# A change to a kernel

A Trainium2 kernel in raw Bass. Each change is traced through the code before it is run; then its result is given, and at the end why.

## The inputs

From the reference program:

~~~python
D_MODEL = 1024
BATCH = 1
SEQ = 512
DEPTH = 2
DEC_BATCH = 1
DEC_SEQ = 32
PAST_LEN = 1024
CHUNK = 64
KEY_BLOCK = 16
N_AB = (DEPTH + 1) // 2
N_C = DEPTH // 2
D_A = D_MODEL
P_A = 64
H_A = D_A // P_A
N_A = 128
G_A = 2
CONV_K = 4
CONV_DIM_A = D_A + 2 * G_A * N_A
H_B = 4
DK_B = D_MODEL // 2 // H_B
DV_B = D_MODEL // H_B
GLA_LOWRANK = 16
GLA_GATE_NORM = 16.0
HGRN_EXPAND = 128
H_C = D_MODEL // HGRN_EXPAND
DK_C = HGRN_EXPAND
DV_C = D_MODEL // H_C
D_C = H_C * DK_C
D_FF = 2816
EPS = 1e-6
TINY = 1e-30
IN_AB = D_A + CONV_DIM_A + H_A + 2 * H_B * DK_B + 2 * H_B * DV_B + GLA_LOWRANK
IN_C = 2 * D_C + 2 * H_C * DV_C
F32 = jnp.float32
kernel_name = 'hybrid_ssd_gla_hgrn2_macaron_stream'
~~~

The reference program's inputs, by name, type and shape:

~~~text
x_prompt: float32 [1, 512, 1024]
x_sample: float32 [1, 32, 1024]
state_ssm: float32 [1, 1, 16, 64, 128]
state_conv: float32 [1, 1, 3, 1536]
state_gla: float32 [1, 1, 4, 128, 256]
state_hgrn: float32 [1, 1, 8, 128, 128]
norm_ffn1: float32 [2, 1024]
ffn1_w_gu: float32 [2, 1024, 5632]
ffn1_w_down: float32 [2, 2816, 1024]
norm_mix: float32 [2, 1024]
ab_w_in: float32 [1, 1024, 5664]
ssm_conv_w: float32 [1, 4, 1536]
ssm_conv_b: float32 [1, 1536]
ssm_dt_bias: float32 [1, 16]
ssm_a_log: float32 [1, 16]
ssm_d: float32 [1, 16]
ssm_norm_w: float32 [1, 1024]
gla_w_gk: float32 [1, 16, 512]
gla_b_gk: float32 [1, 512]
gla_norm_w: float32 [1, 256]
ab_w_out: float32 [1, 2048, 1024]
c_w_in: float32 [1, 1024, 4096]
hgrn_lb_logits: float32 [1, 1024]
hgrn_norm_w: float32 [1, 128]
c_w_out: float32 [1, 1024, 1024]
norm_ffn2: float32 [2, 1024]
ffn2_w_gu: float32 [2, 1024, 5632]
ffn2_w_down: float32 [2, 2816, 1024]
norm_final: float32 [1024]
~~~

## The kernel

This version passes the check below. Parts that the changes do not touch are left out, as marked.

~~~python
from contextlib import ExitStack
import concourse.bass as bass
from concourse import mybir
F = mybir.dt.float32
FR = mybir.dt.float32r
I32 = mybir.dt.int32
ALU = mybir.AluOpType
ACT = mybir.ActivationFunctionType
ds = bass.ds
P = 128
D = 1024
KT = D // P
TP, TS = 512, 32
T = TP + TS
HT = T // 2
FRONT = 288
REST = T - FRONT
CH = 128
NC = TP // CH
# ... lines 20 to 22 left out
GROUPS = [(0, 8), (8, 6), (14, 8)]
PLAIN = 4
PAIRS = FT - PLAIN
KR = 8
# ... lines 27 to 31 left out
CREDIT = 4
# ... lines 33 to 35 left out
V_F1, V_MIX, V_F2, V_FIN, V_CW, V_CB, V_SN = 0, 16, 32, 48, 56, 104, 116
V_GN, V_HN, V_BG, V_LB = 128, 130, 131, 135
NV = 143
NORM_COL = [V_F1, V_MIX, V_F2, V_F1 + 8, V_MIX + 8, V_F2 + 8, V_FIN]
CONV = [8, 9, 10, 11] + list(range(KT))
# ... lines 41 to 46 stand in the diff
    phases, rows = [], []
    def phase(name, n, k):
        phases.append((name, len(rows), n, k))
        rows.extend([k] * n)
    def ffn(tag):
        phase(f"{tag}_up", 2 * PLAIN, KT)
        for g, (_, nf) in enumerate(GROUPS):
            phase(f"{tag}_down{g}", KT, nf)
# ... lines 55 to 72 left out
def build(nc, a, o):
    phases, unit_rows = dense_plan()
    plan = {name: (u, n, k) for name, u, n, k in phases}
    with ExitStack() as ctx:
        def sem(name):
            return ctx.enter_context(nc.semaphore(name))
        def at(name, shape, offset, dt=F):
            return nc.alloc_sbuf_tensor_at(name, [P] + list(shape), dt, offset=offset)
# ... lines 81 to 88 left out
        H = place("H", [KT, T], w)
# ... lines 90 to 92 left out
        raw = [place(f"raw{s}", [KR, P], w) for s in range(4)]
        whi = [place(f"whi{s}", [KR, P], w, FR) for s in range(2)]
        wlo = [place(f"wlo{s}", [KR, P], w, FR) for s in range(2)]
        RS = place("RS", [T], w)
        LR = place("LR", [T], w)
        HSS = at("HSS", [D], w[0])
        SQ = place("SQ", [T], w)
        ACC = place("ACC", [T], w)
        SQ2 = LR
        assert 2 * T >= D
        ident = place("ident", [P], w)
        ones = place("ones", [P], w)
        vec = place("vec", [NV], w)
        cst = place("cst", [36], w)
        LB = place("LB", [4, KT], w)
        eps = place("eps", [1], w)
# ... lines 109 to 111 left out
        free = w[0]
# ... lines 113 to 118 left out
        SQX = place("SQX", [D], w)
        WIDE = place("WIDE", [5, P], w)
        w = [free]
        AB = place("AB", [2, 8, T], w, FR)
        AH, AL = AB[:, 0], AB[:, 1]
        late = w[0] + 2 * 7 * 4 * P * 4 - 9 * HT * 4
        WH, WL, WS = {}, {}, {}
        for b in (1, 0):
            WH[b] = place(f"WH{b}", [7, 4 * P], w, FR)
# ... lines 128 to 133 stand in the diff
        TG = place("TG", [2, T], w)
        AV = place("AV", [T], w)
        UR = place("UR", [HT], w)
        RT = place("RT", [T], w)
        US = place("US", [2, HT], w)
        YRS = place("YRS", [NC + 1], w)
        DH = at("DH", [HT], late)
        XN = at("XN", [HT], late + HT * 4)
        TF = at("TF", [3, HT], late + 2 * HT * 4)
        T3 = at("T3", [4, HT], free + 14 * T * 4)
        YF = at("YF", [2, T], tg_at)
        yout = at("yout", [NC + 1, D], xt_at)
# ... lines 146 to 206 left out
        GM = scan_memory("g_", keep_ab, 2)
# ... lines 208 to 210 left out
        GOB = at("GOB", [2, KT, T], GM["xl_at"], FR)
        GOH, GOL = GOB[:, 0], GOB[:, 1]
        assert GM["qw_at"] == GM["xl_at"] + KT * T * 4
        w = [free]
# ... lines 215 to 220 stand in the diff
        PDF = PD[:, :, :].rearrange("p b c -> p (b c)")
        def line(b):
            at0 = 1024 * (b % 2) + 512 - FRONT
            return PDF[:, at0:at0 + T]
        def pair(b):
            return line(b).rearrange("p (s t) -> p s t", s=2)
        def bank(s, which):
            if s % 2 == 0:
# ... lines 229 to 234 stand in the diff
                out.append((g, nf, [PAIRS * f + t - PLAIN for t in range(f0, f0 + nf) if t >= PLAIN]))
            return out
        def hidden_of(s):
# ... lines 238 to 278 left out
        S = {n: sem(n) for n in names}
# ... lines 280 to 282 left out
        y_stored = sem("y_stored")
        passed = {e: sem(f"waits_passed_{e}") for e in ("sp", "pe")}
        engines = {"sp": nc.sync, "act": nc.scalar, "dve": nc.vector, "pe": nc.tensor, "pool": nc.gpsimd}
        def hold(e, s, value):
            engines[e].wait_ge(s, value)
            if not isinstance(value, int):
                engines[e].sem_inc(passed[e], 1)
# ... lines 290 to 300 left out
        def _(sp):
# ... lines 302 to 312 left out
            def first_loads():
# ... lines 314 to 321 left out
                sp.dma_start(xin[0:TS, NC, :], a["x_sample"].rearrange("b t d -> (b t) d")).then_inc(x_landed[4], 16)
# ... lines 323 to 339 left out
            def ffn(f, gu, down, start=0):
# ... lines 341 to 353 left out
                for g, nf, ss in groups(f):
                    f0 = GROUPS[g][0]
                    u0 = plan[f"{tag}_down{g}"][0]
                    for s in ss[1:]:
                        if s in ss[1:3]:
                            sp.wait_ge(S["lo_ready"], max(u for u in range(u0) if u % 4 // 2 == landing(s)) + 1 + CREDIT)
# ... lines 360 to 363 left out
                    for j in range(KT):
# ... lines 365 to 367 left out
                        load(u, u % 4, dn[:, :, j * P:(j + 1) * P], nf).then_inc(raw_landed[u % 4], 16)
# ... lines 369 to 384 left out
            sp.wait_ge(S["h_ready"], 2 * KT)
# ... lines 386 to 393 left out
            def decay_rows(j):
                if j:
                    sp.wait_ge(S["y_psum"], j)
                sp.dma_start(LM[:, :, :, :].rearrange("p e c t -> p e (c t)"),
                             cum_rows[2 * j:2 * j + 2, 0:TP].unsqueeze(0).broadcast_to([P, 2, TP])).then_inc(S["lm_landed"], 16)
# ... lines 399 to 404 left out
            for b in range(2 * KT):
                col = (COL_XBC, COL_Z)[b % 2] + b // 2 * P
                load(u0 + b, (u0 + b) % 4, win[:, :, col:col + P], KT).then_inc(raw_landed[(u0 + b) % 4], 16)
                if b == 1:
# ... lines 409 to 412 left out
                    sp.dma_start(LMS[0:TS, :, :], cum_rows[:, TP:T].unsqueeze(0).broadcast_to([TS, HA, TS])).then_inc(S["lms_landed"], 16)
# ... lines 414 to 441 left out
            columns("c_heads", lambda b, h: cin[:, :, ds(h * P + b * D, P)])
            for b in range(KT):
                u = plan["c_open"][0] + b if b <= OPEN else plan["c_rest"][0] + b - OPEN - 1
                k = KT - 1 if b < OPEN else KT
                load(u, u % 4, cout[:, 0:k, b * P:(b + 1) * P], k).then_inc(raw_landed[u % 4], 16)
                if b == OPEN:
# ... lines 448 to 454 stand in the diff
            sp.wait_ge(y_stored, 16 * (NC + 1))
            sp.wait_ge(S["sp_stored"], 16 * 13)
            sp.wait_ge(S["ss_stored"], 16 * 13)
        @block.gpsimd
        def _(pool):
            pool.sem_inc(S["lo_ready"], CREDIT)
            pool.memset(rows[:, :, :], 0.0).then_inc(S["consts_made"], 1)
            pool.memset(ident[:, :], 0.0)
            pool.memset(ones[:, :], 1.0)
            pool.memset(eps[:, :], EPS)
# ... lines 465 to 499 left out
            pool.wait_ge(S["unit_done"], plan["ab_heads"][0] + CREDIT)
# ... lines 501 to 505 left out
        def _(act):
            A = act.activation
            def logs_set():
                act.preload_act_table_set("natural_log_exp_and_others")
            def hi(ps, i, k):
# ... lines 511 to 518 stand in the diff
                def body(i, skip=False):
                    for b in range(min(4, n)):
                        if b or not skip:
                            hi(u0 + b + 2, i, k)
# ... lines 523 to 532 left out
            def x_high(e, m, turn, final=False):
                hold("act", S["h_ready"], turn + (e * KT + 1))
                if not final:
                    A(tile(XH, m), tile(H, m), ACT.Copy, scale=vec[:, ds(m + NORM_COL[e], 1)]).then_inc(S["xh_ready"], 1)
            def x_square(e, m, turn):
                hold("act", S["acc_done"], turn + (9 * e - 8))
                A(SQ[:, :], tile(H, m), ACT.Square).then_inc(S["sq_ready"], 1)
            def x_out(e, m, turn, final=False):
                x_high(e, m, turn, final)
                x_square(e, m, turn)
            def rms(e, name=None):
                logs_set()
                if e == 2:
                    act.wait_ge(S["late_rows"], 1)
                    A(LB[:, 1, :], LB[:, 0, :], ACT.Exp).then_inc(S["lb_exp"], 1)
# ... lines 548 to 552 left out
                A(RS[:, :], LR[:, :], ACT.Exp, scale=-0.5).then_inc(S["rs_ready"], 1)
# ... lines 554 to 604 left out
            def t3_highs(f):
                u0 = plan[FFNS[f][0] + "_up"][0]
                act.wait_ge(S["unit_done"], u0 + 2 * PLAIN + CREDIT)
# ... lines 608 to 610 left out
            def ffn(f, e, name=None, final=False, after_first=None):
                tag = FFNS[f][0]
                up0, n, _ = plan[f"{tag}_up"]
# ... lines 614 to 636 left out
                for g, nf, ss in groups(f):
# ... lines 638 to 643 left out
                    for s in ss:
# ... lines 645 to 657 left out
                        else:
                            hi(u0 + 1, 0, nf)
                            last_silu(len(GROUPS) * f + g, s)
                        if s == last - 1:
                            hi(u0, 0, nf)
                        if s + 2 <= last:
                            sum_hi(s + 2)
# ... lines 665 to 671 stand in the diff
                        if j < KT - 2 or closing:
                            hi(ahead, 0, unit_rows[ahead])
                        if not closing:
                            if j == 2:
# ... lines 676 to 679 left out
                                sum_hi(last + 1)
                            if j == 6:
                                plain_hi(last + 2)
                                diff_hi(last + 2)
# ... lines 684 to 713 stand in the diff
            act.dma_start(rows[0:16, 0, :], a["norm_ffn1"].rearrange("l (c p) -> (l c) p", p=P)).then_inc(S["first_rows"], 16)
            act.wait_ge(S["early_psum"], 1)
            A(vec[:, 0:16], PD[:, 2, 0:16], ACT.Copy)
            A(nvec[:, 0:16], PD[:, 2, 0:16], ACT.Copy, scale=-1.0)
            act.drain().then_inc(S["early_vec"], 1)
            def first_x(m):
                act.wait_ge(S["h_ready"], m + 1)
                A(XH[:, m, :], H[:, m, :], ACT.Copy, scale=vec[:, V_F1 + m:V_F1 + m + 1]).then_inc(S["xh_ready"], 1)
            def first_w(u):
                act.wait_ge(raw_landed[u], 16)
                A(whi[u][:, 0:KT, :], raw[u][:, 0:KT, :], ACT.Copy).then_inc(S["hi_ready"], 1)
# ... lines 725 to 749 left out
            A(RCOL[:, :], RCOL[:, :], ACT.Exp, scale=-0.5).then_inc(S["early_vec"], 1)
            hi(2, 0, KT)
            act.wait_ge(S["early_psum"], 2)
            A(RS[:, :], PM[:, 0:2, :].rearrange("p s t -> p (s t)")[:, 0:T], ACT.Copy).then_inc(S["rs_ready"], 1)
# ... lines 754 to 773 left out
            def dt_log():
                act.wait_ge(S["dt_plus"], 1)
                A(LG, U, ACT.Ln).then_inc(S["dt_exp"], 1)
            def first_tap(k):
                act.wait_ge(S["row_placed"], k + 1)
                act.drain()
                A(XLAST[:, 0:6 * NXT].rearrange("p (s r c) -> p c s r", s=2, r=3)[:, CONV[k], :, :],
                  XE[k % 2][:, TP:TP + 2 * (TS + 3)].rearrange("p (s r) -> p s r", s=2)[:, :, 0:3], ACT.Copy).then_inc(S["last_rows"], 1)
                A(CV[k % 2][:, :], XE[k % 2][:, 0:T + 3], ACT.Identity, scale=vec[:, V_CW + CONV[k]:V_CW + CONV[k] + 1],
                  bias=vec[:, V_CB + CONV[k]:V_CB + CONV[k] + 1]).then_inc(S["first_tap"], 1)
            def conv_silu(k):
# ... lines 785 to 787 left out
                A(dst[:, TP:T], CV[k % 2][:, TP + 3:T + 3], ACT.Silu).then_inc(S["xc_ready"], 1)
# ... lines 789 to 815 left out
            def decays(j):
                A(LM[:, :, :, :], LM[:, :, :, :], ACT.Exp, scale=-1.0).then_inc(S["lm_exp"], 1)
            def sample_decays():
                act.wait_ge(S["lms_ready"], 1)
                A(LMS[0:TS, :, :], LMS[0:TS, :, :], ACT.Exp).then_inc(S["lms_ready"], 1)
# ... lines 821 to 825 left out
            def spreads(j):
                act.wait_ge(S["ep_landed"], 32 * (j + 1))
                A(EP[:, :], EP[:, :], ACT.Exp).then_inc(S["ep_ready"], 1)
# ... lines 829 to 835 left out
            def square(j):
                act.wait_ge(S["y_gated"], j + 1)
                A(SQY[:, min(j % 4, 1), :], Y[:, j, :], ACT.Square).then_inc(S["y_squared"], 1)
            def y_rstd(g):
# ... lines 840 to 842 left out
                A(RY[:, :], RY[:, :], ACT.Exp, scale=-0.5).then_inc(S["y_rstd"], 1)
# ... lines 844 to 925 left out
            def heads(name, nh, m, g0, scale, t0):
# ... lines 927 to 941 left out
                def gate_logits(j):
                    absolute = m["kw"][:, j % 2, :]
                    act.wait_ge(S["gk_psum"], j + 1)
                    bias = vec[:, V_BG + j:V_BG + j + 1]
# ... lines 946 to 976 left out
                def end_decay(j):
                    for c in range(NC + 1):
                        t0, t1 = c * CH, (c + 1) * CH if c < NC else T
# ... lines 980 to 1114 left out
            def last_gla():
                weights, turned, far, near, copy_out, rstd, _, _ = heads("ab_heads", 4, GM, 0, 1.0 / 16.0, 0)
# ... lines 1117 to 1145 left out
            def last_hgrn():
# ... lines 1147 to 1165 left out
                def square(turn):
                    act.wait_ge(S["acc_done"], max(turn - 1, 0) + (9 * 5 - 8))
                    A((SQ, SQ2)[turn % 2][:, :], H[:, ORDER[turn], :], ACT.Square).then_inc(S["sq_ready"], 1)
# ... lines 1169 to 1191 left out
            run("ab_outo", lambda i, b: x_out(2, 4 * i + b, 4 * i + b))
# ... lines 1193 to 1197 left out
            ffn(3, 6, final=True)
        @block.vector
        def _(dve):
            TT, STT, TSC = dve.tensor_tensor, dve.scalar_tensor_tensor, dve.tensor_scalar
# ... lines 1202 to 1209 stand in the diff
                    if u < len(unit_rows):
                        lo(u)
                    return
                u = u0 + b + 2
                hold("dve", S["hi_ready"], 4 * i + (u + 1))
                TT(wlo[u % 2][:, 0:k, :], raw[u % 4][:, 0:k, :],
                   whi[u % 2][:, 0:k, :].bitcast(F), ALU.subtract).then_inc(S["lo_ready"], 1)
# ... lines 1217 to 1225 left out
            def run_low(name, evac, count):
                u0, n, _ = plan[name]
                for m in range(n):
                    dve.wait_ge(S["unit_done"], u0 + m + 1 + CREDIT)
                    evac(m, u0 + m, m % 2)
                    if m < count:
                        lo(u0 + m + 2)
            def x_low(e, m, turn):
                hold("dve", S["xh_ready"], turn + (e * KT + 1))
                STT(tile(XL, m), tile(H, m), vec[:, ds(m + NORM_COL[e], 1)], tile(XH, m).bitcast(F),
                    ALU.mult, ALU.subtract).then_inc(S["xl_ready"], 1)
            def sum_square(e, turn):
# ... lines 1238 to 1257 stand in the diff
            def scaled_residual(m, ps):
                TT(RT[:, :], line(ps), RS[:, :], ALU.mult)
                dve.drain().then_inc(S["pair_read"], 1)
                STT(H[:, m, :], RT[:, :], 0.5, H[:, m, :], ALU.mult, ALU.add)
# ... lines 1262 to 1278 left out
            def diff_lo(s):
# ... lines 1280 to 1282 left out
                TT(WL[b][:, 3:5, :], WS[b][:, 0:2, :], WH[b][:, 3:5, :].bitcast(F), ALU.subtract).then_inc(S["pair_low"], 1)
            def plain_lo(s):
                b = s % 2
                dve.wait_ge(S["pair_high"], part_at(s, "plain"))
                TT(WL[b][:, 0:3, :], blocks_of(s)[:, 0:3, :], WH[b][:, 0:3, :].bitcast(F), ALU.subtract).then_inc(S["pair_low"], 1)
            def sum_lo(s):
                b = s % 2
                dve.wait_ge(S["pair_high"], part_at(s, "sum"))
                TT(WL[b][:, 5:7, :], WS[b][:, 2:4, :], WH[b][:, 5:7, :].bitcast(F), ALU.subtract).then_inc(S["pair_low"], 1)
# ... lines 1292 to 1294 left out
            def up_rear(s):
                dve.wait_ge(S["pair_copied"], 3 * s + 3)
                TT(UR[:, :], bank(s, "rear"), US[:, 1, :], ALU.add).then_inc(S["c22_made"], 1)
# ... lines 1298 to 1321 left out
            def act_lo(k, slot):
                dve.wait_ge(S["ah_ready"], k + 1)
                TT(AL[:, slot, :], AV[:, :], AH[:, slot, :].bitcast(F), ALU.subtract).then_inc(S["al_ready"], 1)
# ... lines 1325 to 1343 left out
            def ffn(f, e, begun=False, final=False):
                tag = FFNS[f][0]
                up0, n, _ = plan[f"{tag}_up"]
# ... lines 1347 to 1349 left out
                for b in range(n):
# ... lines 1351 to 1357 left out
                    dve.wait_ge(S["unit_done"], up0 + b + 1 + CREDIT)
                    if b % 2 == 0:
                        TT(TG[:, t % 2, :], line(up0 + b), RS[:, :], ALU.mult)
                        dve.drain().then_inc(S["pair_read"], 1)
                        dve.sem_inc(S["gate_scaled"], 1)
                    else:
# ... lines 1364 to 1366 left out
                        dve.drain().then_inc(S["pair_read"], 1)
# ... lines 1368 to 1385 left out
                for g, nf, ss in groups(f):
# ... lines 1387 to 1394 left out
                    for s in ss:
# ... lines 1396 to 1416 left out
                        if s == last - 1:
                            lo(u0)
# ... lines 1419 to 1421 left out
                            sum_lo(s + 2)
                    last_activation(len(GROUPS) * f + g, last)
                    act_lo(hidden_of(last), slot_of(last))
# ... lines 1425 to 1435 stand in the diff
                            if j == 2:
                                diffs(last + 1)
                                sums(last + 1)
# ... lines 1439 to 1448 left out
            dve.sem_inc(S["pair_read"], CREDIT)
            def take_x(m):
                dve.wait_ge(S["x_psum"], m + 1)
                dve.tensor_copy(H[:, m, :], PM[:, 2 * (m % 2):2 * (m % 2) + 2, :].rearrange("p s t -> p (s t)")[:, 0:T])
                dve.drain().then_inc(S["h_ready"], 1)
# ... lines 1454 to 1458 left out
            for m in range(KT):
# ... lines 1460 to 1462 left out
                STT(XL[:, m, :], H[:, m, :], vec[:, V_F1 + m:V_F1 + m + 1], XH[:, m, :].bitcast(F),
                    ALU.mult, ALU.subtract).then_inc(S["xl_ready"], 1)
# ... lines 1465 to 1475 left out
            TT(LB[:, 0, :], vec[:, V_LB:V_LB + KT], vec[:, V_LB:V_LB + KT], ALU.subtract).then_inc(S["late_rows"], 1)
# ... lines 1477 to 1489 left out
            def small(m, ps, b):
                TT(two(DTG[0:64, :]), pair(ps)[0:64], two(RS[0:64, :]), ALU.mult)
                dve.drain().then_inc(S["pair_read"], 1)
# ... lines 1493 to 1495 left out
            def row(k, ps):
                e, out = XE[k % 2], line(ps)
                dve.wait_ge(S["unit_done"], ps + 1 + CREDIT)
# ... lines 1499 to 1501 left out
                dve.drain().then_inc(S["pair_read"], 1)
# ... lines 1503 to 1513 left out
            def gate_row(m):
                ps = ux + 2 * m + 1
                dve.wait_ge(S["unit_done"], ps + 1 + CREDIT)
                TT(two(SZ[:, m % 2, :]), pair(ps), two(RS[:, :]), ALU.mult).then_inc(S["z_scaled"], 1)
                dve.drain().then_inc(S["pair_read"], 1)
# ... lines 1519 to 1526 left out
            def dt_plus():
                dve.wait_ge(S["dt_exp"], 1)
                TSC(U, E_, 1.0, None, ALU.add).then_inc(S["dt_plus"], 1)
# ... lines 1530 to 1719 left out
            def heads(name, nh, m, g0, weights, first, t0):
# ... lines 1721 to 1724 left out
                scale = 1.0 / 16.0
# ... lines 1726 to 1917 left out
            def gate(m):
                dve.wait_ge(S["unit_done"], plan["ab_g"][0] + m + 1 + CREDIT)
                TT(two(GG[:, m % 2, :]), pair(plan["ab_g"][0] + m), two(RS[:, :]), ALU.mult).then_inc(S["g_scaled"], 1)
                dve.drain().then_inc(S["pair_read"], 1)
# ... lines 1922 to 1925 left out
            def gated_lo(m):
                dve.wait_ge(S["goh_ready"], m + 1)
                TT(GOL[:, m, :], ON[:, m, :], GOH[:, m, :].bitcast(F), ALU.subtract).then_inc(S["gol_ready"], 1)
# ... lines 1929 to 1931 left out
            def last_gla():
                low, products, step_product, add_squares, levels, states, out, _ = heads("ab_heads", 4, GM, 0, V_GN, 1, 0)
# ... lines 1934 to 1972 left out
            def last_hgrn():
                u0 = plan["c_open"][0]
                def part(m):
                    dve.wait_ge(S["unit_done"], u0 + m + 1 + CREDIT)
                    STT(two(H[:, m, :]), pair(u0 + m), 1.0, two(H[:, m, :]), ALU.mult, ALU.add)
                    dve.drain().then_inc(S["pair_read"], 1)
                low, products, step_product, _, levels, states, out, out_lo = heads("c_heads", 8, CM, 4, V_HN, 2, 12)
# ... lines 1980 to 1998 left out
                def whole(m, ps):
                    dve.wait_ge(S["unit_done"], ps + 1 + CREDIT)
                    residual(1.0, m, ps)
                    dve.sem_inc(S["h_ready"], 1)
                def last_row(m):
                    if m < OPEN - 1:
                        dve.wait_ge(S["last_done"], m + 1)
                    else:
                        dve.wait_ge(S["unit_done"], plan["c_last"][0] + 1 + CREDIT)
                    STT(two(H[:, m, :]), PM[:, 2 * (m % 2):2 * (m % 2) + 2, 0:HT], 1.0, two(H[:, m, :]), ALU.mult, ALU.add)
                    dve.drain().then_inc(S["last_read" if m < OPEN - 1 else "pair_read"], 1)
                    dve.sem_inc(S["h_ready"], 1)
# ... lines 2011 to 2013 left out
                def squares(t0, t1):
                    for turn in range(t0, t1):
                        dve.wait_ge(S["sq_ready"], turn + (5 * KT - 7))
                        TT(ACC[:, :], ACC[:, :], (SQ, SQ2)[turn % 2][:, :], ALU.add)
                        dve.drain().then_inc(S["acc_done"], 1)
# ... lines 2019 to 2048 left out
            for j in range(KT):
                dve.wait_ge(S["unit_done"], u0 + j + 1 + CREDIT)
                residual(1.0, j, u0 + j)
                with_x(2, j, j)
                lo(u0 + j + 2)
# ... lines 2054 to 2058 left out
            TT(LB[:, 2, :], LB[:, 1, :], LB[:, 1, :], ALU.subtract)
            dve.drain()
            TSC(LB[:, 3, :], LB[:, 2, :], -1.0, 1.0, ALU.mult, ALU.add)
            ffn(1, 3)
# ... lines 2063 to 2070 stand in the diff
        def _(pe):
            mm = pe.matmul
# ... lines 2073 to 2079 stand in the diff
                mm(rest, hi, x[:, 0, r, FRONT:T], start=first, stop=False)
                if before:
                    before(1)
                mm(rest, hi, x[:, 1, r, FRONT:T], start=False, stop=False)
                mm(front, hi, x[:, 1, r, 0:FRONT], start=False, stop=False)
                mm(front, lo, x[:, 0, r, 0:FRONT], start=False, stop=final)
                return mm(rest, lo, x[:, 0, r, FRONT:T], start=False, stop=final)
            def unit(ps, i, k, x, before=None, order=None):
                hold("pe", S["lo_ready"], 2 * i + (ps + 1 + CREDIT))
                hold("pe", S["pair_read"], 2 * i + (ps - 1 + CREDIT))
                for q, r in enumerate(order or range(k)):
                    last = row_products(ps, r, x, q == 0, q == k - 1, before and (lambda p: before(p, q)))
                last.then_inc(S["unit_done"], 1)
# ... lines 2093 to 2106 left out
            def unit_rows(ps, r0, r1, k, x, before=None):
                if r0 == 0:
                    pe.wait_ge(S["lo_ready"], ps + 1 + CREDIT)
                    pe.wait_ge(S["pair_read"], ps - 1 + CREDIT)
                for r in range(r0, r1):
                    last = row_products(ps, r, x, r == 0, r == k - 1, before and (lambda p: before(p, r)))
                if r1 == k:
                    last.then_inc(S["unit_done"], 1)
# ... lines 2115 to 2119 left out
            def mean_square(e):
                pe.wait_ge(S["acc_done"], 9 * e)
                for s in range(2):
                    last = mm(PM[:, s, 0:HT], ones[:, :], ACC[:, s * HT:(s + 1) * HT], start=True, stop=True)
# ... lines 2124 to 2137 stand in the diff
                    k0, t0 = ((0, 0), (4, 0), (4, HT))[p - 1]
                    moving = XB[:, :, k0:k0 + 4, t0:t0 + HT]
                elif p == 7:
                    moving = XB[:, :, 0:4, HT:T]
# ... lines 2142 to 2144 left out
                for q in range(4):
                    hi, lo = WH[b][:, w, q * P:(q + 1) * P], WL[b][:, w, q * P:(q + 1) * P]
# ... lines 2147 to 2150 left out
            def p1(s, lines_free=0):
                if lines_free:
                    pe.wait_ge(S["pair_read"], lines_free + CREDIT)
# ... lines 2154 to 2185 left out
            def ffn(f, e, final=False):
# ... lines 2187 to 2194 left out
                for g, nf, ss in groups(f):
# ... lines 2196 to 2205 left out
                    for s in ss:
# ... lines 2207 to 2212 left out
                            p5(s + 1)
                            p7(s + 1)
                        else:
                            unit_rows(u0, 0, 2, nf, AB, before)
# ... lines 2217 to 2226 stand in the diff
                pe.transpose(PD[:, 0, 0:P], ident[:, :], ident[:, :])
            pe.wait_ge(S["first_rows"], 16)
            mm(PD[:, 2, 0:16], rows[0:16, 0, :], ident[0:16, 0:16], start=True, stop=True).then_inc(S["early_psum"], 1)
            pe.wait_ge(S["early_rows"], 1)
            def turn_x(m):
# ... lines 2232 to 2235 left out
                if m >= 2:
                    pe.wait_ge(S["h_ready"], m - 1)
# ... lines 2238 to 2240 left out
                mm(PM[:, b + 1, 0:TS], xin[:, NC, m * P:(m + 1) * P], ident[:, 0:TS], start=True, stop=True).then_inc(S["x_psum"], 1)
            def high_rows(u, r):
                if r == 0:
                    pe.wait_ge(S["hi_ready"], u + 1)
# ... lines 2245 to 2249 left out
            def low_rows(u, r0, r1):
                if r0 == 0:
                    pe.wait_ge(S["lo_ready"], u + 1 + CREDIT)
# ... lines 2253 to 2255 left out
                if r1 == KT:
                    last.then_inc(S["unit_done"], 1)
            def rms_columns():
                pe.wait_ge(S["h_ready"], KT)
# ... lines 2260 to 2262 left out
                mm(PM[:, 1, 0:TS], ones[0:TS, :], DG[0:TS, NC, 0:TS], start=True, stop=True).then_inc(S["early_psum"], 1)
# ... lines 2264 to 2310 left out
            def dt_turn():
                pe.wait_ge(S["dt_in"], 1)
                for c in range(NC + 1):
                    t1 = min((c + 1) * CH, T)
                    last = mm(PM[0:t1 - c * CH, 2, c * HA:(c + 1) * HA], DTG[0:HA, c * CH:t1], ident[0:HA, 0:HA], start=True, stop=True)
                last.then_inc(S["dt_turned"], 1)
            def dt_sums():
# ... lines 2318 to 2321 left out
                mm(PM[:, 3, n + NC * HA:2 * n], ones[0:TS, :], dta[0:TS, NC, :], start=True, stop=True).then_inc(S["dct_psum"], 1)
            def dt_rows():
# ... lines 2324 to 2327 left out
                pe.transpose(PM[0:HA, 1, 0:TS], DTT[0:TS, NC, 32:48], ident[0:TS, 0:TS]).then_inc(S["rows_psum"], 1)
# ... lines 2329 to 2351 left out
            def turn(j):
# ... lines 2353 to 2357 left out
                pe.transpose(PM[0:TS, 3, 0:P], XX[:, j % 2, TP:T], ident[:, :]).then_inc(S["x_turned"], 1)
# ... lines 2359 to 2363 left out
            def mean(g):
                pe.wait_ge(S["y_summed"], 3 * g + 3)
                mm(PM[:, 0, :], ones[:, :], SQY[:, 0, 0:TP], start=True, stop=True)
                mm(PM[:, 1, 0:TS], ones[:, :], SQY[:, 0, TP:T], start=True, stop=True).then_inc(S["y_mean"], 1)
# ... lines 2368 to 2441 left out
            def heads(name, nh, m, g0, t0, rows, before=None, after_first=None):
# ... lines 2443 to 2453 left out
                def turns(j):
# ... lines 2455 to 2458 left out
                    for v in range(nv):
# ... lines 2460 to 2462 left out
                        pe.transpose(PM[:, 2 * v + 1, 0:P], m["vw"][:, v, TP:TPAD], ident[:, :]).then_inc(S["turned"], 1)
# ... lines 2464 to 2594 left out
            def last_row(q):
                ps = plan["c_last"][0]
                if q == 0:
                    pe.wait_ge(S["lo_ready"], ps + 1 + CREDIT)
# ... lines 2599 to 2604 left out
                last.then_inc(S["last_done" if q < OPEN - 1 else "unit_done"], 1)
            for q in range(OPEN - 1):
                last_row(q)
            ps = plan["c_rest"][0]
            unit_rows(ps, 0, 2, KT, COB)
            last_row(OPEN - 1)
# ... lines 2611 to 2622 stand in the diff
          "c_w_out", "norm_ffn2", "ffn2_w_gu", "ffn2_w_down", "norm_final"]
OUTPUTS = [("y_p", (1, 512, 1024)), ("y_s", (1, 32, 1024)),
           ("ssm_p", (1, 1, 16, 64, 128)), ("conv_p", (1, 1, 3, 1536)), ("gla_p", (1, 1, 4, 128, 256)), ("hgrn_p", (1, 1, 8, 128, 128)),
           ("ssm_s", (1, 1, 16, 64, 128)), ("conv_s", (1, 1, 3, 1536)), ("gla_s", (1, 1, 4, 128, 256)), ("hgrn_s", (1, 1, 8, 128, 128))]
# ... lines 2627 to 2641 left out
~~~

## The check

Each version is built for the chip and then run in the instruction-level simulator with its race detector on. The run must end, and the outputs must be finite and agree with the reference within bounds. A version can fail by a data race, a semaphore race, a deadlock, NaN or inf, wrong values, a read of memory that it has not written, or a refusal by the build. The simulator fills memory that was never written with NaN and refuses most reads of bytes that still belong to an earlier tile.

## Change 1, to the kernel above

~~~diff
--- before.py
+++ after.py
@@ -41,6 +41,8 @@
 OPEN = 5
 ORDER = [OPEN] + list(range(OPEN)) + list(range(OPEN + 1, KT))
 FFNS = [("l0f1", 0), ("l0f2", 2), ("l1f1", 3), ("l1f2", 5)]
+WHOLE = 3
+CUT = 2 * CH
 W_OF = {1: 0, 2: 1, 4: 2, 7: 3, 5: 4, 6: 5, 3: 6}
 BANK_OF = {1: "front", 2: "front", 6: "sum", 7: "sum", 4: "sum", 5: "rear", 3: "rear"}
 def dense_plan():
@@ -128,6 +130,8 @@
             WL[b] = place(f"WL{b}", [7, 4 * P], w, FR)
             WS[b] = at(f"WS{b}", [4, 4 * P], w[0] - 4 * 4 * P * 4)
         VF = at("VF", [4, 4 * P], late + 9 * HT * 4 - 2 * 7 * 4 * P * 4)
+        KW = at("KW", [KT - WHOLE, 2, KR, P], free + 2 * 8 * T * 4, FR)
+        assert free + (2 * 8 * T + (KT - WHOLE) * 2 * KR * P) * 4 <= w[0]
         xt_at = w[0]
         XT = place("XT", [2, 4, 3, HT], w, FR)
         tg_at = w[0]
@@ -215,6 +219,13 @@
         COB = place("COB", [2, KT, T], w, FR)
         COH, COL = COB[:, 0], COB[:, 1]
         CM = scan_memory("c_", w[0], 1)
+        end_unit = plan[f"{FFNS[-1][0]}_down{len(GROUPS) - 1}"][0]
+        def kept(u):
+            return u >= end_unit + WHOLE
+        def high_of(u):
+            return KW[:, u - end_unit - WHOLE, 0] if kept(u) else whi[u % 2]
+        def low_of(u):
+            return KW[:, u - end_unit - WHOLE, 1] if kept(u) else wlo[u % 2]
         PD = ctx.enter_context(nc.psum_tensor("PD", [P, 4, 512], F))
         PM = ctx.enter_context(nc.psum_tensor("PM", [P, 4, 512], F))
         cum_rows = nc.dram_tensor("cum_rows", (HA, T), F, kind="Internal").ap()
@@ -229,6 +240,14 @@
                 return {"sum": PM[:, 0, 0:HT], "front": PM[:, 2, 0:HT], "rear": PM[:, 3, 0:HT]}[which]
             b = 2 * (1 - plan[FFNS[s // PAIRS][0] + "_down0"][0] % 2)
             return {"sum": PM[:, 1, 0:HT], "front": PD[:, b, 0:HT], "rear": PD[:, b + 1, 0:HT]}[which]
+        end_turns = ([(m, 0, T) for m in range(WHOLE)] + [(m, 0, CUT) for m in range(WHOLE, KT)]
+                 + [(m, CUT, T) for m in range(WHOLE, KT)])
+        def line_of(t):
+            _, t0, t1 = end_turns[t]
+            u = end_unit + t
+            if t1 - t0 == T:
+                return line(u)
+            return PD[:, 2 * (u % 2) + 1, 0:CUT] if t0 == 0 else PD[:, 2 * (u % 2), 0:T - CUT]
         def groups(f):
             out = []
             for g, (f0, nf) in enumerate(GROUPS):
@@ -448,7 +467,10 @@
                     u = plan["c_last"][0]
                     load(u, u % 4, a["c_w_out"][0][(KT - 1) * P:KT * P, 0:OPEN * P].rearrange("p (m n) -> p m n", n=P), OPEN).then_inc(raw_landed[u % 4], 16)
             ffn(3, a["ffn2_w_gu"][1], a["ffn2_w_down"][1])
-            for k, c in enumerate((0, 1, 2, NC)):
+            for c in range(2):
+                sp.wait_ge(S["y_rs"], c + 2)
+                sp.dma_start(o["y_p"][0, c * CH:(c + 1) * CH, :], yout[:, c, :]).then_inc(y_stored, 16)
+            for k, c in enumerate((2, NC)):
                 sp.wait_ge(S["y_scaled"], k + 1)
                 dst = o["y_p"][0, c * CH:(c + 1) * CH, :] if c < NC else o["y_s"][0]
                 sp.dma_start(dst, yout[0:CH if c < NC else TS, c, :]).then_inc(y_stored, 16)
@@ -511,8 +533,11 @@
                 hold("act", raw_landed[ps % 4], 16 * i + 16 * (ps // 4 + 1))
                 if ps == plan["ab_small"][0]:
                     act.wait_ge(S["lowrank_landed"], 16)
-                hold("act", S["unit_done"], 4 * i + (ps - 1 + CREDIT))
-                A(whi[ps % 2][:, 0:k, :], raw[ps % 4][:, 0:k, :], ACT.Copy).then_inc(S["hi_ready"], 1)
+                if kept(ps):
+                    act.wait_ge(S["unit_done"], end_unit + 1 + CREDIT)
+                else:
+                    hold("act", S["unit_done"], 4 * i + (ps - 1 + CREDIT))
+                A(high_of(ps)[:, 0:k, :], raw[ps % 4][:, 0:k, :], ACT.Copy).then_inc(S["hi_ready"], 1)
             def run(name, evac, begun=False):
                 u0, n, k = plan[name]
                 steps = max(n // 4, 1)
@@ -665,7 +690,7 @@
                     act_hi(hidden_of(last), slot_of(last))
                     closing = g == len(GROUPS) - 1
                     if closing and final:
-                        last_outs(f"{tag}_down{g}", e)
+                        last_outs(f"{tag}_down{g}")
                         return
                     for j in range(KT):
                         ahead = u0 + j + 2
@@ -684,30 +709,47 @@
                         if closing:
                             x_out(e, j, j)
                 rms(e, name)
-            def turned_out(m):
-                act.wait_ge(S["yt_psum"], m + 1)
-                A(yout[:, :, m * P:(m + 1) * P], PM[:, 2 * (m % 2):2 * (m % 2) + 2, :].rearrange("p s t -> p (s t)")[:, 0:5 * P]
-                  .rearrange("p (c k) -> p c k", c=NC + 1), ACT.Copy).then_inc(S["yt_copied"], 1)
-            def last_outs(name, e):
-                u0, n, k = plan[name]
+            def turned_out(t):
+                m, t0, t1 = end_turns[t]
+                c0, c1 = t0 // CH, (t1 + CH - 1) // CH
+                act.wait_ge(S["yt_psum"], t + 1)
+                A(yout[:, c0:c1, m * P:(m + 1) * P],
+                  PM[:, 2 * (t % 2):2 * (t % 2) + 2, :].rearrange("p s t -> p (s t)")[:, c0 * P:c1 * P]
+                  .rearrange("p (c k) -> p c k", c=c1 - c0), ACT.Copy).then_inc(S["yt_copied"], 1)
+            def last_outs(name):
+                u0, _, k = plan[name]
+                n = len(end_turns)
+                first = [t for t in range(n) if end_turns[t][1]][0]
                 logs_set()
-                for m in range(n):
-                    if u0 + m + 2 < len(unit_rows):
-                        hi(u0 + m + 2, 0, k)
-                    x_out(e, m, m, True)
-                    if m:
-                        turned_out(m - 1)
-                act.wait_ge(S["y_col"], 1)
-                A(YRS[:, 0:NC], PD[:, 0, 0:NC], ACT.Ln, scale=1.0 / D, bias=eps[:, 0:1])
-                A(YRS[0:TS, NC:NC + 1], PD[0:TS, 0, NC:NC + 1], ACT.Ln, scale=1.0 / D, bias=eps[0:TS, 0:1])
+                for t, (m, t0, t1) in enumerate(end_turns):
+                    if t + 2 < KT:
+                        hi(u0 + t + 2, 0, k)
+                    act.wait_ge(S["h_ready"], 6 * KT + t + 1)
+                    act.wait_ge(S["acc_done"], 9 * 5 + t + 1)
+                    A(SQ[:, t0:t1], H[:, m, t0:t1], ACT.Square).then_inc(S["sq_ready"], 1)
+                    if t:
+                        turned_out(t - 1)
+                    if t == first:
+                        act.wait_ge(S["y_col"], 1)
+                        A(YRS[:, 0:2], PD[:, 1, 0:2], ACT.Ln, scale=1.0 / D, bias=eps[:, 0:1])
+                        act.drain()
+                        A(YRS[:, 0:2], YRS[:, 0:2], ACT.Exp, scale=-0.5)
+                        act.drain().then_inc(S["y_rs"], 1)
+                    if first < t <= first + 2:
+                        c = t - first - 1
+                        act.wait_ge(S["y_rs"], c + 1)
+                        A(yout[:, c, :], yout[:, c, :], ACT.Copy, scale=YRS[:, c:c + 1]).then_inc(S["y_rs"], 1)
+                act.wait_ge(S["y_col"], 2)
+                A(YRS[:, 2:NC], PD[:, 3, 2:NC], ACT.Ln, scale=1.0 / D, bias=eps[:, 0:1])
+                A(YRS[0:TS, NC:NC + 1], PD[0:TS, 3, NC:NC + 1], ACT.Ln, scale=1.0 / D, bias=eps[0:TS, 0:1])
                 turned_out(n - 1)
                 act.drain()
-                A(YRS[:, 0:NC], YRS[:, 0:NC], ACT.Exp, scale=-0.5)
+                A(YRS[:, 2:NC], YRS[:, 2:NC], ACT.Exp, scale=-0.5)
                 A(YRS[0:TS, NC:NC + 1], YRS[0:TS, NC:NC + 1], ACT.Exp, scale=-0.5)
                 act.drain().then_inc(S["y_rs"], 1)
-                act.wait_ge(S["y_rs"], 1)
+                act.wait_ge(S["y_rs"], 4)
                 A(yout[:, 3, :], yout[:, 3, :], ACT.Copy, scale=YRS[:, 3:4]).then_inc(S["y_rs"], 1)
-                act.wait_ge(S["y_rs"], 2)
+                act.wait_ge(S["y_rs"], 5)
                 act.dma_start(o["y_p"][0, 3 * CH:4 * CH, :], yout[:, 3, :]).then_inc(y_stored, 16)
             logs_set()
             act.wait_ge(S["consts_made"], 1)
@@ -1202,8 +1244,8 @@
             def lo(u):
                 k = unit_rows[u]
                 dve.wait_ge(S["hi_ready"], u + 1)
-                TT(wlo[u % 2][:, 0:k, :], raw[u % 4][:, 0:k, :],
-                   whi[u % 2][:, 0:k, :].bitcast(F), ALU.subtract).then_inc(S["lo_ready"], 1)
+                TT(low_of(u)[:, 0:k, :], raw[u % 4][:, 0:k, :],
+                   high_of(u)[:, 0:k, :].bitcast(F), ALU.subtract).then_inc(S["lo_ready"], 1)
             def lo_ahead(u0, b, i, k, last):
                 if last:
                     u = u0 + 4 * i + b + 2
@@ -1238,20 +1280,28 @@
                 hold("dve", S["sq_ready"], turn + (e * KT - 7))
                 TT(ACC[:, :], ACC[:, :], SQ[:, :], ALU.add)
                 dve.drain().then_inc(S["acc_done"], 1)
-            def x_out(e, m, turn, final=False):
-                if not final:
-                    x_low(e, m, turn)
-                sum_square(e, turn)
             def clear_acc():
                 dve.memset(ACC[:, :], 0.0)
                 dve.drain().then_inc(S["acc_done"], 1)
-            def with_x(e, m, turn, final=False):
+            def with_x(e, m, turn):
                 dve.sem_inc(S["h_ready"], 1)
-                if final:
-                    if m >= 2:
-                        dve.wait_ge(S["yt_psum"], m - 1)
-                    TSC(YF[:, m % 2, :], H[:, m, :], vec[:, V_FIN + m:V_FIN + m + 1], None, ALU.mult).then_inc(S["yf_ready"], 1)
-                x_out(e, m, turn, final)
+                x_low(e, m, turn)
+                sum_square(e, turn)
+            def end_turn(t):
+                m, t0, t1 = end_turns[t]
+                dve.wait_ge(S["unit_done"], end_unit + t + 1 + CREDIT)
+                TT(RT[:, t0:t1], line_of(t), RS[:, t0:t1], ALU.mult)
+                dve.drain().then_inc(S["pair_read"], 1)
+                STT(H[:, m, t0:t1], RT[:, t0:t1], 0.5, H[:, m, t0:t1], ALU.mult, ALU.add)
+                dve.drain().then_inc(S["h_ready"], 1)
+                if t >= 2:
+                    dve.wait_ge(S["yt_psum"], t - 1)
+                TSC(YF[:, t % 2, t0:t1], H[:, m, t0:t1], vec[:, V_FIN + m:V_FIN + m + 1], None, ALU.mult).then_inc(S["yf_ready"], 1)
+                if t + 2 < KT:
+                    lo(end_unit + t + 2)
+                dve.wait_ge(S["sq_ready"], 5 * KT + t + 1)
+                TT(ACC[:, t0:t1], ACC[:, t0:t1], SQ[:, t0:t1], ALU.add)
+                dve.drain().then_inc(S["acc_done"], 1)
             def residual(scale, m, ps):
                 STT(two(H[:, m, :]), pair(ps), scale, two(H[:, m, :]), ALU.mult, ALU.add)
                 dve.drain().then_inc(S["pair_read"], 1)
@@ -1425,11 +1475,15 @@
                     closing = g == len(GROUPS) - 1
                     if closing:
                         clear_acc()
+                    if closing and final:
+                        for t in range(len(end_turns)):
+                            end_turn(t)
+                        return
                     for j in range(KT):
                         dve.wait_ge(S["unit_done"], u0 + j + 1 + CREDIT)
                         scaled_residual(j, u0 + j)
                         if closing:
-                            with_x(e, j, j, final)
+                            with_x(e, j, j)
                         if j < KT - 2 or closing and u0 + j + 2 < len(unit_rows):
                             lo(u0 + j + 2)
                         if not closing:
@@ -2063,8 +2117,8 @@
             ffn(2, 4)
             last_hgrn()
             ffn(3, 6, final=True)
-            dve.wait_ge(S["y_rs"], 1)
-            for c in (0, 1, 2, NC):
+            dve.wait_ge(S["y_rs"], 4)
+            for c in (2, NC):
                 n = CH if c < NC else TS
                 TSC(yout[0:n, c, :], yout[0:n, c, :], YRS[0:n, c:c + 1], None, ALU.mult).then_inc(S["y_scaled"], 1)
         @block.tensor
@@ -2073,7 +2127,7 @@
             def row_products(ps, r, x, first, final, before=None):
                 out = line(ps)
                 front, rest = out[:, 0:FRONT], out[:, FRONT:T]
-                hi, lo = whi[ps % 2][:, r, :], wlo[ps % 2][:, r, :]
+                hi, lo = high_of(ps)[:, r, :], low_of(ps)[:, r, :]
                 if before:
                     before(0)
                 mm(front, hi, x[:, 0, r, 0:FRONT], start=first, stop=False)
@@ -2124,14 +2178,34 @@
                 last.then_inc(S["ms_ready"], 1)
             def x_parts(e):
                 return parts_of(S["xh_ready"], S["xl_ready"], e * KT, e * KT)
-            def turn_out(m):
-                pe.wait_ge(S["yf_ready"], m + 1)
-                if m >= 2:
-                    pe.wait_ge(S["yt_copied"], m - 1)
-                b = 2 * (m % 2)
-                for c in range(NC):
-                    pe.transpose(PM[:, b, c * P:(c + 1) * P], YF[:, m % 2, c * CH:(c + 1) * CH], ident[:, :])
-                pe.transpose(PM[0:TS, b + 1, 0:P], YF[:, m % 2, TP:T], ident[:, :]).then_inc(S["yt_psum"], 1)
+            def turn_out(t):
+                _, t0, t1 = end_turns[t]
+                pe.wait_ge(S["yf_ready"], t + 1)
+                if t >= 2:
+                    pe.wait_ge(S["yt_copied"], t - 1)
+                b = 2 * (t % 2)
+                for c in range(t0 // CH, min(t1 // CH, NC)):
+                    last = pe.transpose(PM[:, b, c * P:(c + 1) * P], YF[:, t % 2, c * CH:(c + 1) * CH], ident[:, :])
+                if t1 == T:
+                    last = pe.transpose(PM[0:TS, b + 1, 0:P], YF[:, t % 2, TP:T], ident[:, :])
+                last.then_inc(S["yt_psum"], 1)
+            def half_unit(t):
+                m, t0, t1 = end_turns[t]
+                u = end_unit + m
+                pe.wait_ge(S["lo_ready"], u + 1 + CREDIT)
+                pe.wait_ge(S["pair_read"], end_unit + t - 1 + CREDIT)
+                for r in range(KT):
+                    hi, lo = high_of(u)[:, r, :], low_of(u)[:, r, :]
+                    mm(line_of(t), hi, AB[:, 0, r, t0:t1], start=r == 0, stop=False)
+                    mm(line_of(t), hi, AB[:, 1, r, t0:t1], start=False, stop=False)
+                    last = mm(line_of(t), lo, AB[:, 0, r, t0:t1], start=False, stop=r == KT - 1)
+                last.then_inc(S["unit_done"], 1)
+            def mean_columns(c0, c1, turn):
+                pe.wait_ge(S["acc_done"], 9 * 5 + 1 + turn + 1)
+                for c in range(c0, c1):
+                    n = CH if c < NC else TS
+                    last = mm(PD[0:n, 1 if c < 2 else 3, c:c + 1], ACC[:, c * CH:c * CH + n], ones[:, 0:1], start=True, stop=True)
+                last.then_inc(S["y_col"], 1)
             def product(s, p):
                 b, w, out = s % 2, W_OF[p], bank(s, BANK_OF[p])
                 if p <= 3:
@@ -2217,10 +2291,20 @@
                             p3(s)
                             p4(s)
                             unit_rows(u0, 2, nf, nf, AB, before)
+                    if final and g == len(GROUPS) - 1:
+                        for t in range(1, len(end_turns)):
+                            if t < WHOLE:
+                                unit(u0 + t, 0, nf, AB)
+                            else:
+                                half_unit(t)
+                            turn_out(t - 1)
+                            if t == KT:
+                                mean_columns(0, 2, KT - 1)
+                        turn_out(len(end_turns) - 1)
+                        mean_columns(2, NC + 1, len(end_turns) - 1)
+                        return
                     for j in range(1, KT):
                         unit(u0 + j, 0, nf, AB)
-                        if final and g == len(GROUPS) - 1:
-                            turn_out(j - 1)
             pe.sem_inc(S["unit_done"], CREDIT)
             pe.wait_ge(S["consts_made"], 2)
             for n in range(WARM):
@@ -2611,12 +2695,6 @@
             unit_rows(ps, 2, KT, KT, COB)
             unit_rows(ps + 1, 0, KT, KT, COB)
             ffn(3, 5, True)
-            turn_out(KT - 1)
-            pe.wait_ge(S["acc_done"], 9 * 6)
-            for c in range(NC + 1):
-                n = CH if c < NC else TS
-                last = mm(PD[0:n, 0, c:c + 1], ACC[:, c * CH:c * CH + n], ones[:, 0:1], start=True, stop=True)
-            last.then_inc(S["y_col"], 1)
 INPUTS = ["x_prompt", "x_sample", "state_ssm", "state_conv", "state_gla", "state_hgrn", "norm_ffn1", "ffn1_w_gu",
           "ffn1_w_down", "norm_mix", "ab_w_in", "ssm_conv_w", "ssm_conv_b", "ssm_dt_bias", "ssm_a_log", "ssm_d",
           "ssm_norm_w", "gla_w_gk", "gla_b_gk", "gla_norm_w", "ab_w_out", "c_w_in", "hgrn_lb_logits", "hgrn_norm_w",
~~~

### Trace

1. Hunks in order.
 - `WHOLE = 3`, `CUT = 256`.
 - `KW` [5,2,8,128] FR is laid over old memory at `free + 2*8*T*4`.
 - `end_unit`, `kept`, `high_of` and `low_of` choose `KW`, or `whi`/`wlo` by parity.
 - `end_turns` has 13 entries; `line_of` picks PD banks.
 - SP stores yout chunks 0 and 1 on `y_rs`, chunks 2 and NC on `y_scaled`.
 - ACT `hi` gets another wait for kept units; `turned_out` and `last_outs` are rewritten.
 - DVE `lo` uses the new names; `end_turn` replaces the final path; the tail scales only chunks 2 and NC.
 - PE `row_products` uses the new names; `half_unit`, `mean_columns` and a new `turn_out` are added, the closing loop is new, and the old tail is removed.

2. Turn list. t=0..2 are m=0..2 over 0:544. t=3..7 are m=3..7 over 0:256. t=8..12 are m=3..7 over 256:544. `first` is 8. GROUPS ends in (14, 8), so nf = 8 = KT, and `half_unit`'s `range(KT)` covers all rows.

3. Space of `KW`. AB takes 2·8·544·4 = 34816 bytes from `free`, so `KW` starts at A, the end of AB. It takes 5·2·8·128·4 = 40960 bytes. WH1, WL1, WH0 and WL0 take 4·14336 = 57344, so the assert holds and XT, yout and YF lie above. `KW` overlays WH1, WL1 (with WS1), the first 12288 bytes of WH0, and VF, DH, XN and TF (`late` is A+18880). T3, at `free+14*T*4`, ends exactly at A.

4. Is anything in those bytes still in use when `KW` is first written? The first write is ACT's `hi(end_unit+3)` at t=1, behind `act.wait_ge(S["unit_done"], end_unit + 1 + CREDIT)`. That count is reached when the first down unit has finished. PE issues the last strip's `p3(s)`, `p4(s)` before `unit_rows(u0, 2, nf, nf, AB, before)`, and the Trainium skill's tensor engine page says MATMULs complete in program order, so all WH/WL reads are over. DVE's last temporaries feed `act_lo(hidden_of(last), ...)`, whose AL is what that unit consumes. The `before` body is not printed, but its role in AB readiness is inherited from the code unchanged. ACT's own reads are earlier on its FIFO queue than `act_hi(hidden_of(last), ...)`, whose AH that unit consumes too, so the same wait covers them. `lo` into `KW` follows `hi_ready`, so it is later still.

5. Who writes each `KW` slot before it is read? ACT runs `hi(u0+t+2)` for t=0..5, that is units +2..+7; DVE runs `lo(end_unit+t+2)` for the same t. Units +3..+7 give indices 0..4. `half_unit` waits `lo_ready >= u+1+CREDIT` with u = end_unit+m, and `lo` waits `hi_ready >= u+1`. At t=8..12 the same slot is read again, and nothing rewrites it. Unit +2 still uses `whi`, under the old wait `ps-1+CREDIT` = end_unit+1+CREDIT. The operands are FR and 3-D after the integer indices, the shape of `whi`.

6. PD banks. `line(u)` covers flat 224..768 of a bank pair: 288 columns in the even bank, 256 in the odd. First halves write `PD[:, 2*(u%2)+1, 0:256]`, second halves `PD[:, 2*(u%2), 0:288]`; each is one bank and one group, so `start=r == 0` clears no other open group. `half_unit(t)` waits `pair_read >= end_unit+t-1+CREDIT`, meaning turn t-2, the same parity, has been read. At t=3 that is turn 1, at t=8 turn 6, at t=12 turn 10; `end_turn` increments once after each drained read. Bank reuse is ordered.

7. Does `mean_columns(0, 2, KT-1)` hit a live bank? It writes PD bank 1 after waiting `acc_done >= 45+1+7+1 = 54`. The clear brings the count to 46 and turn 7 to 54, so turns 3..7, the last users of odd banks, have been read. Turns 8..12 live in banks 0 and 2. ACT's Ln then reads bank 1 while PE and DVE stay in even banks. The last call writes bank 3 at 46+13 = 59, the final count. PE reads `ACC[:, 0:256]` while DVE adds into 256:544: disjoint bytes.

8. Counts on the square chain. ACT waits `h_ready >= 48+t+1` and `acc_done >= 45+t+1`; for t=0 these are 49 and 46, equal to the old `turn+(e*KT+1)` and `turn+(9*e-8)` at e=6. DVE waits `sq_ready >= 41+t`, the old value. SQ is a single buffer, and ACT's square t waits for add t-1. `end_turn` drains the H write before `h_ready` and before the YF multiply.

9. YF and PM. DVE writes YF slot t%2 after `yt_psum >= t-1`, so turn t-2 has been transposed. PE writes PM pair t%2 after `yt_copied >= t-1`, so turn t-2 has been copied. For a second half, c runs 2,3 plus the sample row; `turned_out` copies c0=2..c1=(544+127)//128=5. A first half copies 0..2. The copy of PM rows 32..127 in the sample column is the former shape, and those yout rows are never stored.

10. Can the loop deadlock? PE at t=8: `half_unit(8)` needs turn 6 read; `turn_out(7)` needs yf 8 and yt_copied 6; the mean needs turn 7's add. DVE's turn 7 needs ACT's square 7 and `yt_psum >= 6`, which is `turn_out(5)`, issued after unit 6. ACT at t=8 squares turn 8, copies turn 7, then waits `y_col >= 1`, issued by PE straight after `turn_out(7)`. At t=12, DVE needs `yt_psum >= 11`, which is `turn_out(10)` after unit 11. No engine waits on something behind itself.

11. `y_rs`. ACT's drain at t=8 gives 1, t=9 gives 2, t=10 gives 3, the closing drain 4, chunk 3 gives 5. SP waits 2 and 3; DVE waits 4; the ACT store waits 5. All increments come from one queue, each after its predecessor, since ACT itself waits on 1 and 2 at t=9 and 10, and the drain precedes 4. Chunks 0 and 1 have all eight m blocks after `turned_out(7)`, before the drain giving 1. Later copies touch yout chunks 2..4 only, so SP's reads are undisturbed. Stores number 2+2+1 = 5, matching `16 * (NC + 1)`.

12. Removed lines: the old tail's `acc_done >= 54` and `turn_out(KT-1)` reappear as 54/59 and `turn_out(len(end_turns)-1)`. The DVE `x_out` is folded into `with_x`; no printed DVE call to it remains. Raw reloads in `ffn` have unprinted waits, but each raw slot is still released by the same `lo` counts.

13. Weighing: no fault was found. The riskiest access is ACT's first write of `KW` over the strip weights and temporaries; the wait on `end_unit + 1 + CREDIT` together with in-order MATMUL completion closes it. The forecast is a pass, with residual doubt from the unprinted users of the overlaid bytes.

Verdict before the run: it passes the check (chance of passing: 82 in 100).

### Result

The version passed the check. It also gave the right result on a Trainium2 chip.

## Why change 1 passed

A near version failed with a data race:

~~~text
PsumBankConflict: PSUM bank conflict (core 0): PE WRITE(PM) and the earlier Activation READ(PM) both use PSUM bank 7, partitions 0-31, and nothing orders them: the earlier instruction is Activation instruction #1726 and engine PE is only synchronized with Activation instructions through #1725.
Prior Instruction I-5172 : ACT Activation wait:S[y_col]>=1 out=[dt.float32@YRS_96_set:[[5, 128], [1, 2]]] in=[dt.float32@PM_set+1792:[[2048, 128], [1, 2]], dt.float32@eps_70_set:[[1, 128], [1, 1]], 0.0009765625, 0] func=ActivationFunctionType.Ln 
[cut]
~~~

From that version to this one:

~~~diff
--- before.py
+++ after.py
@@ -732,5 +732,5 @@
                     if t == first:
                         act.wait_ge(S["y_col"], 1)
-                        A(YRS[:, 0:2], PM[:, 3, 256:258], ACT.Ln, scale=1.0 / D, bias=eps[:, 0:1])
+                        A(YRS[:, 0:2], PD[:, 1, 0:2], ACT.Ln, scale=1.0 / D, bias=eps[:, 0:1])
                         act.drain()
                         A(YRS[:, 0:2], YRS[:, 0:2], ACT.Exp, scale=-0.5)
@@ -741,6 +741,6 @@
                         A(yout[:, c, :], yout[:, c, :], ACT.Copy, scale=YRS[:, c:c + 1]).then_inc(S["y_rs"], 1)
                 act.wait_ge(S["y_col"], 2)
-                A(YRS[:, 2:NC], PM[:, 3, 258:260], ACT.Ln, scale=1.0 / D, bias=eps[:, 0:1])
-                A(YRS[0:TS, NC:NC + 1], PM[0:TS, 3, 260:261], ACT.Ln, scale=1.0 / D, bias=eps[0:TS, 0:1])
+                A(YRS[:, 2:NC], PD[:, 3, 2:NC], ACT.Ln, scale=1.0 / D, bias=eps[:, 0:1])
+                A(YRS[0:TS, NC:NC + 1], PD[0:TS, 3, NC:NC + 1], ACT.Ln, scale=1.0 / D, bias=eps[0:TS, 0:1])
                 turned_out(n - 1)
                 act.drain()
@@ -2205,5 +2205,5 @@
                 for c in range(c0, c1):
                     n = CH if c < NC else TS
-                    last = mm(PM[0:n, 3, 256 + c:257 + c], ACC[:, c * CH:c * CH + n], ones[:, 0:1], start=True, stop=True)
+                    last = mm(PD[0:n, 1 if c < 2 else 3, c:c + 1], ACC[:, c * CH:c * CH + n], ones[:, 0:1], start=True, stop=True)
                 last.then_inc(S["y_col"], 1)
             def product(s, p):
~~~

The place most easily broken is the early mean: its two columns sit in PSUM while the second halves still run. `mean_columns(0, 2, KT - 1)` writes PD bank 1 after `acc_done` reaches 54, so turns 3 to 7, the last users of the odd PD banks, have been read. From then on `line_of` gives turns 8 to 12 only `PD[:, 2 * (u % 2), 0:T - CUT]`, banks 0 and 2. No matmul follows into bank 1, so ACT's Ln there needs no release.

In the near version those columns were `PM[:, 3, 256 + c:257 + c]`, in the bank the message calls 7. `turn_out(9)` has b = 2 and transposes the sample rows into `PM[0:TS, b + 1, 0:P]`, partitions 0-31 of that bank. It waits `yt_copied` >= 8, which is `turned_out(7)`. ACT issues that copy just before the Ln, which increments nothing PE waits on. This fits "only synchronized with Activation instructions through #1725" against #1726; the message names the Ln, and the transpose is the likely PE write. The columns differ, yet the bank and quadrant are shared. The PSUM page states the rule: such accesses by two engines need order whatever the address. The message applies it. The near version on a chip: not run.

The trace in hindsight. Step 7 decided it: "ACT's Ln then reads bank 1 while PE and DVE stay in even banks" is the property whose loss failed the near version. The last step instead ranked the first `KW` write as riskiest; that write passed. Recounted: 40960 bytes for `KW`, thresholds 54 and 59, 13 turns, `y_rs` reaching 5, five stores. Step 4 rested partly on left-out lines (`before`, the temporaries' readers) and step 12 on the unprinted raw reload waits. The pass settles these for the simulator, and the chip gave the right result.

To carry over. When a small result is placed in a PSUM bank during a loop, list every later access, read or write, by another engine to that bank and quadrant, whatever the columns, and check that its wait covers the reader of the small result and not merely the copy before it.
